# A change to a kernel

A Trainium2 kernel in Tile for eight cores. Each change is traced through the code before it is run; then its result is given, and at the end why.

## The inputs

From the reference program:

~~~python
D_MODEL = 1024
BATCH = 1
SEQ = 2048
DEPTH = 1
GDN_HEADS = 8
GDN_HEAD_DIM = 128
GDN_WIDTH = GDN_HEADS * GDN_HEAD_DIM
GDN_CONV = 4
CHUNK = 64
CONV_WIDTH = 1024
SHORT_CONV = 3
MIX_WIDTH = GDN_WIDTH + CONV_WIDTH
EPS = 1e-6
PROJ_SPLITS = (
    3 * GDN_WIDTH,
    GDN_WIDTH,
    GDN_HEADS,
    GDN_HEADS,
    CONV_WIDTH,
    CONV_WIDTH,
    CONV_WIDTH,
    CONV_WIDTH,
)
PROJ_WIDTH = sum(PROJ_SPLITS)
kernel_name = "hybrid_gdn_shortconv_block"
_drawn_inputs = setup_float32
def setup_float32(seed: int = 0) -> dict:
    key = jax.random.key(0)
    ks = jax.random.split(key, 12)
    f32 = jnp.float32
    x = jax.random.normal(ks[0], (BATCH, SEQ, D_MODEL), f32)
    norm_in_w = 1.0 + 0.02 * jax.random.normal(ks[1], (DEPTH, D_MODEL), f32)
    w_in = jax.random.normal(ks[2], (DEPTH, D_MODEL, PROJ_WIDTH), f32) * D_MODEL ** -0.5
    conv_qkv_w = jax.random.normal(ks[3], (DEPTH, GDN_CONV, 3 * GDN_WIDTH), f32) * GDN_CONV ** -0.5
    A_log = jnp.log(jax.random.uniform(ks[4], (DEPTH, GDN_HEADS), f32, minval=1.0, maxval=16.0))
    dt = jnp.exp(jax.random.uniform(ks[5], (DEPTH, GDN_HEADS), f32,
                                    minval=math.log(1e-3), maxval=math.log(1e-1)))
    dt_bias = dt + jnp.log(-jnp.expm1(-dt))
    gdn_norm_w = 1.0 + 0.02 * jax.random.normal(ks[6], (DEPTH, GDN_HEAD_DIM), f32)
    conv_w = jax.random.normal(ks[7], (DEPTH, SHORT_CONV, CONV_WIDTH), f32) * SHORT_CONV ** -0.5
    conv_b = 0.01 * jax.random.normal(ks[8], (DEPTH, CONV_WIDTH), f32)
    w_out = jax.random.normal(ks[9], (DEPTH, MIX_WIDTH, D_MODEL), f32) * MIX_WIDTH ** -0.5
    final_norm_w = 1.0 + 0.02 * jax.random.normal(ks[10], (D_MODEL,), f32)
    return {"x": x, "norm_in_w": norm_in_w, "w_in": w_in, "conv_qkv_w": conv_qkv_w,
            "A_log": A_log, "dt_bias": dt_bias, "gdn_norm_w": gdn_norm_w,
            "conv_w": conv_w, "conv_b": conv_b, "w_out": w_out,
            "final_norm_w": final_norm_w}
def setup_float32(seed=0):
    import zlib
    import numpy as np
    out = dict(_drawn_inputs(seed))
    spreads = {}
    factors = {'norm_in_w': 2.811, 'gdn_norm_w': 7.763, 'conv_b': 8.0, 'final_norm_w': 2.923}
    for name, (base, spread) in spreads.items():
        noise = np.random.default_rng([zlib.crc32(name.encode()), seed]).standard_normal(out[name].shape)
        drawn = base * np.exp(spread * noise) if base else spread * noise
        out[name] = jnp.asarray(drawn.astype(out[name].dtype))
    for name, factor in factors.items():
        out[name] = (out[name] * factor).astype(out[name].dtype)
    return out
def setup_inputs():
    return {k: jnp.asarray(v).astype(jnp.bfloat16) for k, v in setup_float32(0).items()}
~~~

## The kernel

This version passes the check below. Lines that stand in the diff are not repeated here, as marked.

~~~python
from concourse import mybir
import concourse.bass as bass
BF = mybir.dt.bfloat16
F32 = mybir.dt.float32
I32 = mybir.dt.int32
AF = mybir.ActivationFunctionType
OP = mybir.AluOpType
GROUPS = [list(range(8))]
EPS = 1e-6
def input_shard_spec():
    return {}
def bc(ap, axis, n):
    u = ap.unsqueeze(axis)
    shp = list(u.shape)
    shp[axis] = n
    return u.to_broadcast(shp)
def kernel(tc, ins, outs):
    nc = tc.nc
    out = outs[0]
    x = ins["x"][0]
    w_in = ins["w_in"][0].rearrange("(k p) c -> p k c", p=128)
    w_out = ins["w_out"][0].rearrange("(k p) c -> p k c", p=128)
    cq = ins["conv_qkv_w"][0]
    cw = ins["conv_w"][0]
    pid = nc.sync.partition_id()
    from contextlib import ExitStack
    with ExitStack() as es:
        cst = es.enter_context(tc.sbuf_pool(name="cst", bufs=1))
        big = es.enter_context(tc.sbuf_pool(name="big", bufs=4))
        wk = es.enter_context(tc.sbuf_pool(name="wk", bufs=2))
# ... lines 31 to 73 stand in the diff
        nc.vector.tensor_copy(out=ident[:], in_=identf[:])
        uincl = cst.tile([128, 128], F32, name="uincl")
        nc.vector.tensor_tensor(out=uincl[:], in0=ji[:], in1=ii[:], op=OP.is_le)
        lstr = cst.tile([128, 128], F32, name="lstr")
        nc.vector.tensor_tensor(out=lstr[:], in0=ji[:], in1=ii[:], op=OP.is_gt)
        uinb = cst.tile([128, 128], BF, name="uinb")
        nc.vector.tensor_copy(out=uinb[:], in_=uincl[:])
        ustr = cst.tile([128, 128], F32, name="ustr")
        nc.vector.tensor_tensor(out=ustr[:], in0=ji[:], in1=ii[:], op=OP.is_lt)
        xu = cst.tile([128, 128], F32, name="xu")
        nc.vector.tensor_tensor(out=xu[:], in0=xi[:], in1=ustr[:], op=OP.mult)
        onef = cst.tile([128, 128], F32, name="onef")
        nc.vector.memset(onef[:], 1.0)
        oneb = cst.tile([128, 1], BF, name="oneb")
        nc.vector.memset(oneb[:], 1.0)
        nh = cst.tile([128, 8], F32, name="nh")
# ... lines 90 to 95 stand in the diff
            nc.vector.tensor_scalar(out=t[:], in0=xu[:], scalar1=float(2 ** l), scalar2=None, op0=OP.is_ge)
            gl.append(t)
        msk = []
        for l in range(7):
            t = cst.tile([128, 128], BF, name=f"msk{l}")
            nc.vector.tensor_tensor(out=t[:], in0=gl[l][:], in1=gl[l + 1][:], op=OP.subtract)
            msk.append(t)
        E = []
        for l in range(1, 7):
# ... lines 105 to 127 stand in the diff
            nc.vector.reciprocal(out=rstd[:, h:h + 1], in_=rstd[:, h:h + 1])
            xs = wk.tile([128, 1024], BF, tag="yo", name="xs", bufs=1)
            nc.vector.tensor_scalar(out=xs[:], in0=xt[h][:], scalar1=rstd[:, h:h + 1], scalar2=None, op0=OP.mult)
            pt = ps.tile([128, 8, 128], BF, tag="g", name="pt")
            for kb in range(8):
# ... lines 133 to 143 stand in the diff
        pre = cst.tile([128, 2, 8], F32, name="pre")
        gsend = cst.tile([128, 8, 2, 2], F32, name="gsend")
        gall = cst.tile([128, 8, 2, 2], F32, name="gall")
        nc.vector.tensor_tensor(out=pre[:], in0=pg[:, :, 8:16], in1=bc(dtb[:], 1, 2), op=OP.add)
        nc.scalar.activation(out=pre[:], in_=pre[:], func=AF.Softplus)
        th = cst.tile([128, 2, 8], F32, name="th")
        nc.scalar.activation(out=th[:], in_=pg[:, :, 0:8], func=AF.Tanh, scale=0.5)
        nc.scalar.activation(out=negA[:], in_=alg[:], func=AF.Exp)
        nc.vector.tensor_scalar(out=gsend[:, :, :, 0].rearrange("p s h -> p h s"), in0=th[:], scalar1=0.5, scalar2=0.5, op0=OP.mult, op1=OP.add)
        nc.vector.scalar_tensor_tensor(out=gsend[:, :, :, 1].rearrange("p s h -> p h s"), in0=pre[:], scalar=-1.0, in1=bc(negA[:], 1, 2), op0=OP.mult, op1=OP.mult)
        with tc.collective(replica_groups=GROUPS, shared_outs=[gall[:]], sems=1, stream="gate") as cc:
# ... lines 155 to 160 stand in the diff
        nc.vector.tensor_copy(out=gv[:].rearrange("p (h r) -> p h r", h=2), in_=gall[:, :, :, 1].rearrange("p r h -> p h r"))
        pgc = ps.tile([128, 3, 16], F32, tag="g", name="pgc")
        mm(pgc[:, 0, :], uincl[:], gv[:])
        mm(pgc[:, 1, :], lstr[:], gv[:])
# ... lines 165 to 170 stand in the diff
            pd = ps.tile([128, 4, 128], F32, tag="g", name="pd")
            pe = ps.tile([128, 4, 128], F32, tag="lev", bufs=1, name="pe")
            for n in range(4):
                c = sb * 4 + n
                lg = wk.tile([128, 128], F32, name="lg")
# ... lines 176 to 297 stand in the diff
                for m in range(2):
# ... lines 299 to 306 stand in the diff
                pqm = ps.tile([128, 2, 2, 128], F32, tag="g", name="pqm")
                s2 = slice(n2 * 2, n2 * 2 + 2)
                for m in range(2):
                    n = n2 * 2 + m
# ... lines 311 to 429 stand in the diff
~~~

## The check

Each version is built for the chip and then run in the instruction-level simulator with its race detector on. The run must end, and the outputs must be finite and agree with the reference within bounds. A version can fail by a data race, a semaphore race, a deadlock, NaN or inf, wrong values, a read of memory that it has not written, or a refusal by the build. The simulator fills memory that was never written with NaN and refuses most reads of bytes that still belong to an earlier tile. Tile gives a tile its slot at its first write; tiles of one tag take their slots in the order in which the code first writes them, while other ready work may be reordered; a deadlock over slots is found when the kernel is built. The race detector takes semaphore waits and drains, with what follows from them, as order. Queue order serves between TensorE's matmuls and transposes, except in the row-tile case below; on another engine it does not order a compute instruction's write after an earlier compute instruction's read, whatever the distance. It also counts as data races, when nothing orders them, two engines on one PSUM bank and 32-partition quadrant, reads included; two matmuls from different row tiles of one tiling mode into one bank and quadrant; and two Pool instructions in which different Q7 cores both read or both write the same 16 partitions, the cores being counted from each operand's start partition. A wait on an engine's compute instruction covers its earlier compute instructions. Most reads of SBUF or PSUM bytes last written under another tensor's name are refused, padding included.

## Change 1, to the kernel above

~~~diff
--- before.py
+++ after.py
@@ -31,43 +31,37 @@
         ps = es.enter_context(tc.psum_pool(name="ps", bufs=2))
         def mm(o, l, r, start=True, stop=True, **kw):
             return nc.tensor.matmul(o, lhsT=l, rhs=r, start=start, stop=stop, **kw)
-        xt = [cst.tile([128, 1024], BF, name=f"xt{h}") for h in range(2)]
+        xt = [cst.tile([128, 1024], BF, name="xt0"), wk.tile([128, 1024], BF, tag="yt", name="xt1", bufs=1)]
         nc.sync.dma_start(out=xt[0][:], in_=x[bass.ds(pid * 128, 128), :])
         prm = cst.tile([32, 128], BF, name="prm")
         nc.vector.memset(prm[:], 0.0)
-        nc.sync.dma_start(out=prm[0:8, :], in_=ins["norm_in_w"][0].rearrange("(k p) -> k p", p=128))
+        prn = cst.tile([32, 128], BF, name="prn")
+        nc.vector.memset(prn[:], 0.0)
+        nc.scalar.dma_start(out=prn[0:8, :], in_=ins["norm_in_w"][0].rearrange("(k p) -> k p", p=128))
+        nc.scalar.dma_start(out=prn[8:9, :], in_=ins["gdn_norm_w"][:, :])
         wab = cst.tile([128, 8, 16], BF, name="wab")
-        nc.sync.dma_start(out=wab[:], in_=w_in[:, :, 4096:4112])
+        nc.scalar.dma_start(out=wab[:], in_=w_in[:, :, 4096:4112])
         dtb = cst.tile([128, 8], BF, name="dtb")
-        nc.sync.dma_start(out=dtb[:], in_=ins["dt_bias"][:, :].to_broadcast([128, 8]))
+        nc.scalar.dma_start(out=dtb[:], in_=ins["dt_bias"][:, :].to_broadcast([128, 8]))
         alg = cst.tile([128, 8], BF, name="alg")
-        nc.sync.dma_start(out=alg[:], in_=ins["A_log"][:, :].to_broadcast([128, 8]))
+        nc.scalar.dma_start(out=alg[:], in_=ins["A_log"][:, :].to_broadcast([128, 8]))
+        nc.sync.dma_start(out=xt[1][:], in_=x[bass.ds(pid * 128 + 1024, 128), :])
+        nc.sync.dma_start(out=prm[8:20, :], in_=cq[:, :].rearrange("j (b c) -> j b c", b=3)[:, :, bass.ds(pid * 128, 128)])
+        nc.sync.dma_start(out=prm[20:23, :], in_=cw[:, bass.ds(pid * 128, 128)])
+        nc.sync.dma_start(out=prm[23:24, :], in_=ins["conv_b"][:, bass.ds(pid * 128, 128)])
         COLS = [0, 1024, 2048, 3072, 6160, 5136, 4112, 7184]
         W = [cst.tile([128, 8, 128], BF, name=f"w{i}") for i in range(8)]
         def loadw(i):
-            nc.sync.dma_start(out=W[i][:], in_=w_in[:, :, bass.ds(pid * 128 + COLS[i], 128)])
+            return nc.sync.dma_start(out=W[i][:], in_=w_in[:, :, bass.ds(pid * 128 + COLS[i], 128)])
+        loadw(1)
         loadw(0)
-        loadw(1)
-        loadw(2)
-        nc.sync.dma_start(out=prm[8:20, :], in_=cq[:, :].rearrange("j (b c) -> j b c", b=3)[:, :, bass.ds(pid * 128, 128)])
-        nc.sync.dma_start(out=prm[20:23, :], in_=cw[:, bass.ds(pid * 128, 128)])
-        nc.sync.dma_start(out=prm[23:24, :], in_=ins["conv_b"][:, bass.ds(pid * 128, 128)])
-        nc.sync.dma_start(out=prm[24:25, :], in_=ins["gdn_norm_w"][:, :])
-        loadw(3)
-        nc.sync.dma_start(out=xt[1][:], in_=x[bass.ds(pid * 128 + 1024, 128), :])
-        for i in range(4, 8):
-            loadw(i)
-        fnw = cst.tile([128, 1024], BF, name="fnw")
-        nc.sync.dma_start(out=fnw[:], in_=ins["final_norm_w"][:].unsqueeze(0).to_broadcast([128, 1024]))
-        wo = cst.tile([128, 16, 1024], BF, name="wo")
-        for i in range(4):
-            nc.sync.dma_start(out=wo[:, 4 * i:4 * i + 4, :], in_=w_out[:, 4 * i:4 * i + 4, :])
         ji = cst.tile([128, 128], I32, name="ji")
         ii = cst.tile([128, 128], I32, name="ii")
         nc.gpsimd.iota(ji[:], [[0, 128]], base=0, channel_multiplier=1)
         nc.gpsimd.iota(ii[:], [[1, 128]], base=0, channel_multiplier=0)
         xi = cst.tile([128, 128], I32, name="xi")
         nc.vector.tensor_tensor(out=xi[:], in0=ji[:], in1=ii[:], op=OP.bitwise_xor)
+        pairi = cst.tile([128, 128], I32, name="pairi")
         identf = cst.tile([128, 128], F32, name="identf")
         nc.vector.tensor_tensor(out=identf[:], in0=ji[:], in1=ii[:], op=OP.is_equal)
         ident = cst.tile([128, 128], BF, name="ident")
@@ -90,6 +84,9 @@
         nc.vector.memset(nh[:], -0.5)
         epst = cst.tile([128, 1], F32, name="epst")
         nc.vector.memset(epst[:], EPS)
+        pair = cst.tile([128, 128], F32, name="pair")
+        nc.vector.tensor_single_scalar(out=pairi[:], in_=xi[:], scalar=63, op=OP.bitwise_and)
+        nc.vector.tensor_scalar(out=pair[:], in0=pairi[:], scalar1=0.0, scalar2=None, op0=OP.is_equal)
         gl = []
         for l in range(8):
             t = cst.tile([128, 128], BF, name=f"gge{l}")
@@ -105,23 +102,33 @@
             t = cst.tile([128, 4, 128], BF, name=f"E{l}")
             nc.gpsimd.tensor_copy(out=t[:], in_=bc(ident[:], 1, 4))
             E.append(t)
+        pn = ps.tile([128, 32], BF, tag="g", name="pn")
+        nc.tensor.transpose(pn[:], prn[:], ident[0:32, 0:32])
+        nw = cst.tile([128, 16], F32, name="nw")
+        nc.vector.tensor_copy(out=nw[:], in_=pn[:, 0:16])
+        gnw = nw[:, 8:9]
         pp = ps.tile([128, 32], BF, tag="g", name="pp")
         nc.tensor.transpose(pp[:], prm[:], ident[0:32, 0:32])
         par_t = cst.tile([128, 32], F32, name="par_t")
         nc.vector.tensor_copy(out=par_t[:], in_=pp[:])
-        nw = par_t[:, 0:8]
         def cqw(b, j):
             return par_t[:, 8 + j * 3 + b:9 + j * 3 + b]
         def cww(j):
             return par_t[:, 20 + j:21 + j]
         cbb = par_t[:, 23:24]
-        gnw = par_t[:, 24:25]
         ss = cst.tile([128, 2], F32, name="ss")
         rstd = cst.tile([128, 2], F32, name="rstd")
         mine = [cst.tile([128, 8, 128], BF, name=f"mine{h}") for h in range(2)]
         ev = [[big.tile([128, 8, 4, 128], BF, tag="big", name=f"ev{h}{g}") for g in range(2)] for h in range(2)]
         junk = cst.tile([128, 1024], BF, name="junk")
         pg = ps.tile([128, 2, 16], F32, tag="o", bufs=1, name="pg")
+        mine_inst = [[None, None], [None, None]]
+        def gather(h, g):
+            sl = slice(4 * g, 4 * g + 4)
+            with tc.collective(replica_groups=GROUPS, shared_outs=[ev[h][g][:]], sems=1, stream=f"ag{h}{g}") as cc:
+                (recv,) = cc.sems
+                inc = cc.remote_dma_broadcast_einops(ev[h][g][:].rearrange("p r k t -> p r (k t)"), mine[h][:, sl, :].rearrange("p k t -> p (k t)"), remote_sem=recv, repeat="R p f -> S p R f")
+                cc.wait_inc(recv, inc, acquire=[ev[h][g][:]])
         for h in range(2):
             nc.scalar.activation(out=junk[:], in_=xt[h][:], func=AF.Square, accum_out=ss[:, h:h + 1])
             nc.scalar.activation(out=rstd[:, h:h + 1], in_=ss[:, h:h + 1], func=AF.Sqrt, scale=1.0 / 1024, bias=epst[:])
@@ -133,11 +140,9 @@
                 nc.tensor.transpose(pt[:, kb, :], xs[:, kb * 128:(kb + 1) * 128], ident[:])
             for g in range(2):
                 sl = slice(4 * g, 4 * g + 4)
-                nc.vector.tensor_tensor(out=mine[h][:, sl, :], in0=pt[:, sl, :], in1=bc(nw[:, sl], 2, 128), op=OP.mult)
-                with tc.collective(replica_groups=GROUPS, shared_outs=[ev[h][g][:]], sems=1, stream=f"ag{h}{g}") as cc:
-                    (recv,) = cc.sems
-                    inc = cc.remote_dma_broadcast_einops(ev[h][g][:].rearrange("p r k t -> p r (k t)"), mine[h][:, sl, :].rearrange("p k t -> p (k t)"), remote_sem=recv, repeat="R p f -> S p R f")
-                    cc.wait_inc(recv, inc, acquire=[ev[h][g][:]])
+                mine_inst[h][g] = nc.vector.tensor_tensor(out=mine[h][:, sl, :], in0=pt[:, sl, :], in1=bc(nw[:, sl], 2, 128), op=OP.mult)
+                if h == 0:
+                    gather(h, g)
             for kb in range(8):
                 mm(pg[:, h, :], mine[h][:, kb, :], wab[:, kb, :], start=(kb == 0), stop=(kb == 7))
         negA = cst.tile([128, 8], F32, name="negA")
@@ -155,6 +160,27 @@
             (recv,) = cc.sems
             inc = cc.remote_dma_broadcast_einops(gall[:].rearrange("p r h k -> p r (h k)"), gsend[:].rearrange("p r h k -> p r (h k)"), remote_sem=recv, rearrange="R P S F -> S P R F")
             cc.wait_inc(recv, inc, acquire=[gall[:]])
+        gather(1, 0)
+        gather(1, 1)
+        def after(inst, dep):
+            tc.add_manual_dep(inst.ins, dep.ins.name, mybir.DependencyInfo(mybir.DependencyClass.Sync, mybir.DependencyReason.DATA), reason="order")
+        after(loadw(2), mine_inst[0][1])
+        loadw(3)
+        after(loadw(4), mine_inst[1][1])
+        for i in range(5, 8):
+            loadw(i)
+        fnw = cst.tile([128, 1024], BF, name="fnw")
+        nc.sync.dma_start(out=fnw[:], in_=ins["final_norm_w"][:].unsqueeze(0).to_broadcast([128, 1024]))
+        fnw2 = cst.tile([128, 512], BF, name="fnw2")
+        xr = [cst.tile([128, 512], BF, name=f"xr{q}") for q in range(2)]
+        for hf in range(2):
+            pr, sl = slice(hf * 64, hf * 64 + 64), slice(hf * 512, hf * 512 + 512)
+            nc.sync.dma_start(out=fnw2[pr, :], in_=ins["final_norm_w"][sl].unsqueeze(0).to_broadcast([64, 512]))
+            for q in range(2):
+                nc.sync.dma_start(out=xr[q][pr, :], in_=x[bass.ds(pid * 64 + 1024 + q * 512, 64), sl])
+        wo = cst.tile([128, 16, 1024], BF, name="wo")
+        for i in range(4):
+            nc.sync.dma_start(out=wo[:, 4 * i:4 * i + 4, :], in_=w_out[:, 4 * i:4 * i + 4, :])
         beta = cst.tile([128, 16], F32, name="beta")
         gv = cst.tile([128, 16], F32, name="gv")
         nc.vector.tensor_copy(out=beta[:].rearrange("p (h r) -> p h r", h=2), in_=gall[:, :, :, 0].rearrange("p r h -> p h r"))
@@ -165,6 +191,7 @@
         mm(pgc[:, 2, :], onef[:], gv[:])
         eg3 = cst.tile([128, 3, 16], F32, name="eg3")
         nc.scalar.activation(out=eg3[:], in_=pgc[:], func=AF.Exp)
+        last_exp = [None]
         DT = cst.tile([128, 16, 128], BF, name="DT")
         EGB = cst.tile([128, 16, 128], BF, name="EGB")
         for sb in range(4):
@@ -176,122 +203,160 @@
                 nc.vector.tensor_scalar(out=lg[:], in0=lstr[:], scalar1=gv[:, c:c + 1], scalar2=None, op0=OP.mult)
                 mm(pd[:, n, :], lg[:], uincl[:])
                 mm(pe[:, n, :], gv[:, c:c + 1].to_broadcast([128, 128]), uincl[:])
-            dtmp = wk.tile([128, 4, 128], BF, name="dtmp")
+            dtmp = wk.tile([128, 4, 128], BF, tag="sq", name="dtmp")
             nc.scalar.activation(out=dtmp[:], in_=pd[:], func=AF.Exp)
-            nc.scalar.activation(out=EGB[:, sb * 4:sb * 4 + 4, :], in_=pe[:], func=AF.Exp)
+            last_exp[0] = nc.scalar.activation(out=EGB[:, sb * 4:sb * 4 + 4, :], in_=pe[:], func=AF.Exp)
             nc.vector.tensor_tensor(out=DT[:, sb * 4:sb * 4 + 4, :], in0=dtmp[:], in1=bc(uinb[:], 1, 4), op=OP.mult)
         Sf = cst.tile([128, 128], F32, name="Sf")
-        mixo = [cst.tile([128, 8, 128], BF, name=f"mixo{h}") for h in range(2)]
-        mixc = [cst.tile([128, 8, 128], BF, name=f"mixc{h}") for h in range(2)]
-        allo = [cst.tile([128, 8, 128], BF, name=f"allo{h}") for h in range(2)]
-        allc = [cst.tile([128, 8, 128], BF, name=f"allc{h}") for h in range(2)]
-        def proj(blk, sb, bufs=2):
+        NT = [128, 64, 64]
+        mixo = [cst.tile([128, 8, NT[q]], BF, name=f"mixo{q}") for q in range(3)]
+        mixc = [cst.tile([128, 8, NT[q]], BF, name=f"mixc{q}") for q in range(3)]
+        allo = [cst.tile([128, 8, NT[q]], BF, name=f"allo{q}") for q in range(3)]
+        allc = [cst.tile([128, 8, NT[q]], BF, name=f"allc{q}") for q in range(3)]
+        def mixslice(m, sb):
+            if sb < 2:
+                t = m[0][:, sb * 4:sb * 4 + 4, :]
+            else:
+                t = m[sb - 1][:]
+            return t.rearrange("p s t -> p (s t)")
+        def proj(blk, sb, res):
             h, r0 = sb // 2, (sb % 2) * 4
             p = ps.tile([128, 512], F32, tag="proj", name="pj")
+            res.append(p)
             for kb in range(8):
                 mm(p[:], W[blk][:, kb, :], ev[h][kb // 4][:, r0:r0 + 4, kb % 4, :], start=(kb == 0), stop=(kb == 7))
-            return p
+                if kb % 2 == 1:
+                    yield
         prevP = [None, None, None]
+        prevC = [None]
         Sb_prev = [None]
-        def gdn(sb):
-            h = sb // 2
-            E_ = E
-            cs = slice(sb * 4, sb * 4 + 4)
-            kq = wk.tile([128, 4, 2, 128], BF, name="kq")
-            kT = wk.tile([128, 4, 128], BF, name="kT")
-            vT = wk.tile([128, 4, 128], BF, name="vT", bufs=1)
+        st = [dict() for _ in range(4)]
+        def genA(sb):
+            d = st[sb]
+            kq = d["kq"] = wk.tile([128, 4, 2, 128], BF, name="kq")
+            kT = d["kT"] = wk.tile([128, 4, 128], BF, name="kT")
+            vT = d["vT"] = wk.tile([128, 4, 128], BF, name="vT", bufs=1)
             dst = [kq[:, :, 1, :], kT[:], vT[:]]
             for b in (1, 0, 2):
-                p = proj(b, sb)
+                r = []
+                yield from proj(b, sb, r)
                 P = wk.tile([128, 515], BF, name=f"P{b}")
                 if sb == 0:
                     nc.gpsimd.memset(P[:, 0:3], 0.0)
                 else:
                     nc.gpsimd.tensor_copy(out=P[:, 0:3], in_=prevP[b][:, 512:515])
                 prevP[b] = P
-                nc.scalar.activation(out=P[:, 3:515], in_=p[:], func=AF.Copy)
+                nc.scalar.activation(out=P[:, 3:515], in_=r[0][:], func=AF.Copy)
                 t = [wk.tile([128, 512], BF, name=f"t{j}") for j in range(4)]
                 for j in range(4):
                     nc.vector.tensor_scalar(out=t[j][:], in0=P[:, j:j + 512], scalar1=cqw(b, j), scalar2=None, op0=OP.mult)
+                    if j % 2 == 1:
+                        yield
                 nc.vector.tensor_tensor(out=t[0][:], in0=t[0][:], in1=t[1][:], op=OP.add)
                 nc.vector.tensor_tensor(out=t[2][:], in0=t[2][:], in1=t[3][:], op=OP.add)
+                yield
                 nc.vector.tensor_tensor(out=t[0][:], in0=t[0][:], in1=t[2][:], op=OP.add)
-                nc.scalar.activation(out=dst[b], in_=t[0][:].rearrange("p (n t) -> p n t", n=4), func=AF.Silu)
+                act = nc.scalar.activation(out=dst[b], in_=t[0][:].rearrange("p (n t) -> p n t", n=4), func=AF.Silu)
+                if sb == 0 and b == 1:
+                    tc.add_manual_dep(act.ins, last_exp[0].ins.name, mybir.DependencyInfo(mybir.DependencyClass.NoSync, mybir.DependencyReason.DATA), reason="table")
+                yield
+        def genZ(sb):
+            r = []
+            yield from proj(3, sb, r)
+            sz = st[sb]["sz"] = wk.tile([128, 512], BF, name="sz")
+            nc.scalar.activation(out=sz[:], in_=r[0][:], func=AF.Silu)
+            yield
+        def par(t, l, odd):
+            b = 2 ** l
+            return t.rearrange("p n (m e b) -> p n m e b", e=2, b=b)[:, :, :, odd, :]
+        def genB(sb):
+            d = st[sb]
+            kq, kT, vT = d["kq"], d["kT"], d["vT"]
+            cs = slice(sb * 4, sb * 4 + 4)
             qT = kq[:, :, 1, :]
             k2 = wk.tile([128, 4, 128], BF, tag="sq", name="k2")
             q2 = wk.tile([128, 4, 128], BF, tag="sq", name="q2")
             nc.scalar.activation(out=k2[:], in_=kT[:], func=AF.Square)
-            nc.scalar.activation(out=q2[:], in_=qT, func=AF.Square)
+            nc.gpsimd.tensor_tensor(out=q2[:], in0=qT, in1=qT, op=OP.mult)
+            qd = wk.tile([128, 4, 128], BF, name="qd")
+            nc.gpsimd.tensor_tensor(out=qd[:], in0=qT, in1=EGB[:, cs, :], op=OP.mult)
+            yield
             pss = ps.tile([128, 8], F32, tag="g", name="pss")
             for n in range(4):
                 mm(pss[:, n:n + 1], k2[:, n, :], oneb[:])
                 mm(pss[:, 4 + n:5 + n], q2[:, n, :], oneb[:])
-            sk = wk.tile([128, 8], F32, name="sk")
-            nc.vector.tensor_scalar(out=sk[:], in0=pss[:], scalar1=EPS, scalar2=None, op0=OP.add)
+            sq = wk.tile([128, 4], F32, name="sqq")
+            nc.vector.tensor_scalar(out=sq[:], in0=pss[:, 4:8], scalar1=EPS, scalar2=128.0 * 128.0 * EPS, op0=OP.add, op1=OP.mult)
+            sk = wk.tile([128, 4], F32, name="sk")
+            nc.vector.tensor_scalar(out=sk[:], in0=pss[:, 0:4], scalar1=EPS, scalar2=None, op0=OP.add)
             rk = wk.tile([128, 4], F32, name="rk")
-            nc.gpsimd.tensor_tensor(out=rk[:], in0=sk[:, 0:4], in1=nh[:, 0:4], op=OP.pow)
-            cv = wk.tile([128, 4], F32, name="cv")
+            nc.gpsimd.tensor_tensor(out=rk[:], in0=sk[:], in1=nh[:, 0:4], op=OP.pow)
+            vk = wk.tile([128, 4, 2, 128], BF, name="vk")
+            UAK = wk.tile([128, 4, 3, 128], BF, name="UAK")
+            yield
+            rc = wk.tile([128, 4], F32, name="rc")
+            nc.vector.reciprocal(out=rc[:], in_=sk[:])
             cn = wk.tile([128, 4], F32, name="cn")
             cnb = wk.tile([128, 4], BF, name="cnb")
             ce = wk.tile([128, 4], F32, name="ce")
+            cv = wk.tile([128, 4], F32, name="cv")
+            nc.vector.scalar_tensor_tensor(out=cnb[:], in0=rc[:], scalar=-1.0, in1=beta[:, cs], op0=OP.mult, op1=OP.mult)
+            pcb = ps.tile([128, 4, 128], F32, tag="g", name="pcb")
+            for n in range(4):
+                mm(pcb[:, n, :], cnb[:, n:n + 1].to_broadcast([128, 128]), ident[:])
+            nc.vector.scalar_tensor_tensor(out=cn[:], in0=rc[:], scalar=-1.0, in1=beta[:, cs], op0=OP.mult, op1=OP.mult)
+            nc.vector.tensor_tensor(out=ce[:], in0=cn[:], in1=eg3[:, 0, cs], op=OP.mult)
+            yield
+            nc.vector.tensor_tensor(out=kq[:, :, 0, :], in0=pcb[:], in1=kT[:], op=OP.mult)
             nc.vector.tensor_tensor(out=cv[:], in0=rk[:], in1=beta[:, cs], op=OP.mult)
-            nc.vector.scalar_tensor_tensor(out=cn[:], in0=rk[:], scalar=-1.0, in1=cv[:], op0=OP.mult, op1=OP.mult)
-            nc.vector.tensor_copy(out=cnb[:], in_=cn[:])
-            nc.vector.tensor_tensor(out=ce[:], in0=cn[:], in1=eg3[:, 0, cs], op=OP.mult)
-            ptk = ps.tile([128, 2, 4, 128], BF, tag="g", name="ptk")
-            for n in range(4):
-                nc.tensor.transpose(ptk[:, 0, n, :], kT[:, n, :], ident[:])
-            for n in range(4):
-                nc.tensor.transpose(ptk[:, 1, n, :], vT[:, n, :], ident[:])
-            vk = wk.tile([128, 4, 2, 128], BF, name="vk")
-            UAK = wk.tile([128, 4, 3, 128], BF, name="UAK")
-            nc.vector.tensor_tensor(out=UAK[:, :, 2, :], in0=ptk[:, 0], in1=bc(eg3[:, 1, cs], 2, 128), op=OP.mult)
-            nc.vector.tensor_tensor(out=vk[:, :, 1, :], in0=ptk[:, 0], in1=bc(ce[:], 2, 128), op=OP.mult)
-            nc.vector.tensor_tensor(out=vk[:, :, 0, :], in0=ptk[:, 1], in1=bc(cv[:], 2, 128), op=OP.mult)
-            pcb = ps.tile([128, 4, 128], F32, tag="g", name="pcb")
-            for n in range(4):
-                mm(pcb[:, n, :], cnb[:, n:n + 1].to_broadcast([128, 128]), ident[:])
-            nc.vector.tensor_tensor(out=kq[:, :, 0, :], in0=pcb[:], in1=kT[:], op=OP.mult)
+            yield
             for n2 in range(2):
                 pkk = ps.tile([128, 2, 2, 128], F32, tag="g", name="pkk")
                 for m in range(2):
                     n = n2 * 2 + m
                     mm(pkk[:, m], kT[:, n, :], kq[:, n])
                 nc.vector.tensor_tensor(out=UAK[:, n2 * 2:n2 * 2 + 2, 0:2, :], in0=pkk[:], in1=bc(DT[:, sb * 4 + n2 * 2:sb * 4 + n2 * 2 + 2, :], 2, 2), op=OP.mult)
-            Um = []
-            for l in range(7):
-                u = wk.tile([128, 4, 128], BF, name=f"Um{l}", bufs=1)
-                nc.gpsimd.tensor_tensor(out=u[:], in0=UAK[:, :, 0, :], in1=bc(msk[l][:], 1, 4), op=OP.mult)
-                Um.append(u)
+                yield
+            Um = [wk.tile([128, 4, 128], BF, name=f"Um{l}", bufs=1) for l in range(7)]
             R = wk.tile([128, 4, 128], BF, name="R")
             T = wk.tile([128, 4, 128], BF, name="T")
+            nc.vector.tensor_tensor(out=Um[0][:], in0=UAK[:, :, 0, :], in1=bc(msk[0][:], 1, 4), op=OP.mult)
             nc.vector.tensor_tensor(out=R[:], in0=Um[0][:], in1=bc(ident[:], 1, 4), op=OP.add)
+            for l in range(1, 7):
+                nc.gpsimd.tensor_tensor(out=Um[l][:], in0=UAK[:, :, 0, :], in1=bc(msk[l][:], 1, 4), op=OP.mult)
+            yield
             nc.vector.transpose(out=T[:].rearrange("p a b -> p (a b)"), in_=R[:].rearrange("p a b -> p (a b)"))
-            def par(t, l, odd):
-                b = 2 ** l
-                nb = 128 // (2 * b)
-                return t.rearrange("p n (m e b) -> p n m e b", e=2, b=b)[:, :, :, odd, :]
+            ptk = ps.tile([128, 2, 4, 128], BF, tag="g", name="ptk")
+            for n in range(4):
+                nc.tensor.transpose(ptk[:, 0, n, :], kT[:, n, :], ident[:])
+                nc.tensor.transpose(ptk[:, 1, n, :], vT[:, n, :], ident[:])
+            yield
+            for n in range(4):
+                nc.scalar.activation(out=UAK[:, n, 2, :], in_=ptk[:, 0, n, :], func=AF.Copy, scale=eg3[:, 1, sb * 4 + n:sb * 4 + n + 1])
+                nc.scalar.activation(out=vk[:, n, 1, :], in_=ptk[:, 0, n, :], func=AF.Copy, scale=ce[:, n:n + 1])
+                nc.scalar.activation(out=vk[:, n, 0, :], in_=ptk[:, 1, n, :], func=AF.Copy, scale=cv[:, n:n + 1])
+                if n % 2 == 1:
+                    yield
             for l in range(1, 7):
                 b = 2 ** l
                 nb = 64 // b
-                Et = E_[l - 1]
+                Et = E[l - 1]
                 pe_ = ps.tile([128, 4, nb, b], F32, tag="lev", bufs=1, name="pe_")
                 for n in range(4):
                     mm(pe_[:, n], Um[l][:, n, :], par(T[:], l, 0)[:, n])
-                idb = ident[:].rearrange("p (m e b) -> p m e b", e=2, b=b)[:, :, 0, :]
-                if nb == 1:
-                    nc.vector.tensor_tensor(out=Et[:, :, 0:64], in0=pe_[:, :, 0, :], in1=bc(ident[:, 0:64], 1, 4), op=OP.add)
-                else:
-                    for n in range(4):
-                        nc.vector.tensor_tensor(out=par(Et[:], l, 0)[:, n], in0=pe_[:, n], in1=idb, op=OP.add)
+                idb = bc(ident[:].rearrange("p (m e b) -> p m e b", e=2, b=b)[:, :, 0, :], 1, 4)
+                nc.vector.tensor_tensor(out=par(Et[:], l, 0), in0=pe_[:], in1=idb, op=OP.add)
+                yield
                 ptr = ps.tile([128, 2, 4, nb, b], F32, tag="levtr", bufs=1, name="ptr")
                 for n in range(4):
-                    mm(ptr[:, 0, n], Et[:, n, :], par(R[:], l, 1)[:, n])
                     if l < 6:
                         mm(ptr[:, 1, n], R[:, n, :], par(Et[:], l, 0)[:, n])
-                nc.scalar.activation(out=par(R[:], l, 1).rearrange("p n m b -> p (n m) b"), in_=ptr[:, 0].rearrange("p n m b -> p (n m) b"), func=AF.Copy)
+                for n in range(4):
+                    mm(ptr[:, 0, n], Et[:, n, :], par(R[:], l, 1)[:, n])
                 if l < 6:
                     nc.scalar.activation(out=par(T[:], l, 0).rearrange("p n m b -> p (n m) b"), in_=ptr[:, 1].rearrange("p n m b -> p (n m) b"), func=AF.Copy)
+                nc.scalar.activation(out=par(R[:], l, 1).rearrange("p n m b -> p (n m) b"), in_=ptr[:, 0].rearrange("p n m b -> p (n m) b"), func=AF.Copy)
+                yield
             uw = wk.tile([128, 4, 2, 128], BF, name="uw")
             for n2 in range(2):
                 puw = ps.tile([128, 2, 2, 128], F32, tag="g", name="puw")
@@ -299,8 +364,7 @@
                     n = n2 * 2 + m
                     mm(puw[:, m], R[:, n, :], vk[:, n])
                 nc.scalar.activation(out=uw[:, n2 * 2:n2 * 2 + 2], in_=puw[:], func=AF.Copy)
-            qd = wk.tile([128, 4, 128], BF, name="qd")
-            nc.vector.tensor_tensor(out=qd[:], in0=qT, in1=EGB[:, cs, :], op=OP.mult)
+                yield
             QP = wk.tile([128, 4, 128], BF, name="QP")
             MT = wk.tile([128, 4, 128], BF, name="MT")
             for n2 in range(2):
@@ -311,119 +375,169 @@
                     mm(pqm[:, m], uw[:, n, 1, :], UAK[:, n, 1:3, :])
                 nc.vector.tensor_tensor(out=QP[:, s2, :], in0=pqm[:, :, 0, :], in1=qd[:, s2, :], op=OP.add)
                 nc.scalar.activation(out=MT[:, s2, :], in_=pqm[:, :, 1, :], func=AF.Copy)
+                yield
+            d.update(sq=sq, UAK=UAK, uw=uw, QP=QP, MT=MT)
+        def genC(sb):
+            d = st[sb]
+            UAK, uw, QP, MT = d["UAK"], d["uw"], d["QP"], d["MT"]
             po = ps.tile([128, 4, 128], F32, tag="o", bufs=1, name="po")
             for n in range(4):
                 c = sb * 4 + n
                 Sb = Sb_prev[0]
+                if c < 15:
+                    pS = ps.tile([128, 128], F32, tag="S", bufs=1, name="pS")
+                    mm(pS[:], UAK[:, n, 2, :], uw[:, n, 0, :], start=True, stop=(c == 0))
+                    Sn = wk.tile([128, 128], BF, name="Sn")
+                    if c == 0:
+                        nc.vector.tensor_copy(out=Sn[:], in_=pS[:])
+                        nc.vector.tensor_copy(out=Sf[:], in_=pS[:])
+                    else:
+                        mm(pS[:], MT[:, n, :], Sb[:], start=False, stop=True)
+                        nc.vector.scalar_tensor_tensor(out=Sn[:], in0=Sf[:], scalar=eg3[:, 2, c:c + 1], in1=pS[:], op0=OP.mult, op1=OP.add)
+                        nc.vector.scalar_tensor_tensor(out=Sf[:], in0=Sf[:], scalar=eg3[:, 2, c:c + 1], in1=pS[:], op0=OP.mult, op1=OP.add)
+                    Sb_prev[0] = Sn
                 mm(po[:, n, :], uw[:, n, 0, :], UAK[:, n, 1, :], start=True, stop=(c == 0))
                 if c > 0:
                     mm(po[:, n, :], Sb[:], QP[:, n, :], start=False, stop=True)
-                if c == 15:
-                    break
-                pS = ps.tile([128, 128], F32, tag="S", bufs=1, name="pS")
-                mm(pS[:], UAK[:, n, 2, :], uw[:, n, 0, :], start=True, stop=(c == 0))
-                Sn = wk.tile([128, 128], BF, name="Sn")
-                if c == 0:
-                    nc.vector.tensor_copy(out=Sn[:], in_=pS[:])
-                    nc.vector.tensor_copy(out=Sf[:], in_=pS[:])
-                else:
-                    mm(pS[:], MT[:, n, :], Sb[:], start=False, stop=True)
-                    nc.vector.scalar_tensor_tensor(out=Sn[:], in0=Sf[:], scalar=eg3[:, 2, c:c + 1], in1=pS[:], op0=OP.mult, op1=OP.add)
-                    nc.vector.scalar_tensor_tensor(out=Sf[:], in0=Sf[:], scalar=eg3[:, 2, c:c + 1], in1=pS[:], op0=OP.mult, op1=OP.add)
-                Sb_prev[0] = Sn
-            pz = proj(3, sb)
-            sz = wk.tile([128, 4, 128], BF, name="sz")
-            nc.scalar.activation(out=sz[:].rearrange("p a b -> p (a b)"), in_=pz[:], func=AF.Silu)
+                yield
+            sz = d["sz"]
             o2 = wk.tile([128, 4, 128], BF, tag="sq", name="o2")
             nc.scalar.activation(out=o2[:], in_=po[:], func=AF.Square)
-            oz = wk.tile([128, 4, 128], BF, name="oz", bufs=1)
-            nc.vector.scalar_tensor_tensor(out=oz[:].rearrange("p a b -> p (a b)"), in0=po[:].rearrange("p a b -> p (a b)"), scalar=gnw, in1=sz[:].rearrange("p a b -> p (a b)"), op0=OP.mult, op1=OP.mult)
-            pso = ps.tile([128, 4], F32, tag="g", name="pso")
+            oz = wk.tile([128, 512], BF, name="oz", bufs=1)
+            nc.vector.scalar_tensor_tensor(out=oz[:], in0=po[:].rearrange("p a b -> p (a b)"), scalar=gnw, in1=sz[:], op0=OP.mult, op1=OP.mult)
+            yield
+            pso = ps.tile([128, 8], F32, tag="g", name="pso")
             for n in range(4):
                 mm(pso[:, n:n + 1], o2[:, n, :], oneb[:])
             mo = wk.tile([128, 4], F32, name="mo")
-            nc.vector.tensor_scalar(out=mo[:], in0=sk[:, 4:8], scalar1=128.0 * 128.0 * EPS, scalar2=None, op0=OP.mult)
-            nc.vector.tensor_tensor(out=mo[:], in0=pso[:], in1=mo[:], op=OP.add)
+            nc.vector.tensor_tensor(out=mo[:], in0=pso[:, 0:4], in1=d["sq"][:], op=OP.add)
+            yield
             ro = wk.tile([128, 4], F32, name="ro")
             nc.gpsimd.tensor_tensor(out=ro[:], in0=mo[:], in1=nh[:, 0:4], op=OP.pow)
             rob = wk.tile([128, 4], BF, name="rob")
             nc.vector.tensor_scalar(out=rob[:], in0=ro[:], scalar1=float(128.0 ** 0.5), scalar2=None, op0=OP.mult)
-            pro = ps.tile([128, 4, 128], F32, tag="g", name="pro")
-            for n in range(4):
-                mm(pro[:, n, :], rob[:, n:n + 1].to_broadcast([128, 128]), ident[:])
-            s0 = (sb % 2) * 4
-            nc.vector.tensor_tensor(out=mixo[h][:, s0:s0 + 4, :], in0=pro[:], in1=oz[:], op=OP.mult)
-        prevC = [None]
-        def convb(sb):
-            h = sb // 2
-            s0 = (sb % 2) * 4
-            ph = proj(4, sb)
+            yield
+            pro = ps.tile([128, 512], F32, tag="g", name="pro")
+            for n in range(4):
+                mm(pro[:, n * 128:n * 128 + 128], rob[:, n:n + 1].to_broadcast([128, 128]), ident[:])
+            nc.vector.tensor_tensor(out=mixslice(mixo, sb), in0=pro[:], in1=oz[:], op=OP.mult)
+            yield
+            if sb > 0:
+                a2a(allo[sb - 1], mixo[sb - 1], f"ao{sb}")
+        def genD(sb):
+            r = []
+            yield from proj(4, sb, r)
             hc = wk.tile([128, 512], BF, name="hc", bufs=1)
-            nc.scalar.activation(out=hc[:], in_=ph[:], func=AF.Copy)
-            pc = proj(5, sb)
+            nc.scalar.activation(out=hc[:], in_=r[0][:], func=AF.Copy)
+            yield from proj(5, sb, r)
             C = wk.tile([128, 514], BF, name="C")
             if sb == 0:
                 nc.gpsimd.memset(C[:, 0:2], 0.0)
             else:
                 nc.gpsimd.tensor_copy(out=C[:, 0:2], in_=prevC[0][:, 512:514])
             prevC[0] = C
-            nc.vector.tensor_tensor(out=C[:, 2:514], in0=pc[:], in1=hc[:], op=OP.mult)
-            t = [wk.tile([128, 512], BF, tag=f"t{j}", name=f"ct{j}") for j in range(3)]
+            nc.vector.tensor_tensor(out=C[:, 2:514], in0=r[1][:], in1=hc[:], op=OP.mult)
+            yield
+            t = [wk.tile([128, 512], BF, name=f"ct{j}", tag=f"t{j}") for j in range(3)]
             nc.vector.tensor_scalar(out=t[0][:], in0=C[:, 0:512], scalar1=cww(0), scalar2=cbb, op0=OP.mult, op1=OP.add)
             nc.vector.tensor_scalar(out=t[1][:], in0=C[:, 1:513], scalar1=cww(1), scalar2=None, op0=OP.mult)
+            yield
             nc.vector.tensor_scalar(out=t[2][:], in0=C[:, 2:514], scalar1=cww(2), scalar2=None, op0=OP.mult)
             nc.vector.tensor_tensor(out=t[0][:], in0=t[0][:], in1=t[1][:], op=OP.add)
+            yield
             nc.vector.tensor_tensor(out=t[0][:], in0=t[0][:], in1=t[2][:], op=OP.add)
-            pb = proj(6, sb)
+            yield from proj(6, sb, r)
             y = wk.tile([128, 512], BF, name="y", bufs=1)
-            nc.vector.tensor_tensor(out=y[:], in0=pb[:], in1=t[0][:], op=OP.mult)
-            pzc = proj(7, sb)
-            szc = wk.tile([128, 512], BF, name="szc")
-            nc.scalar.activation(out=szc[:], in_=pzc[:], func=AF.Silu)
-            nc.vector.tensor_tensor(out=mixc[h][:, s0:s0 + 4, :].rearrange("p a b -> p (a b)"), in0=y[:], in1=szc[:], op=OP.mult)
+            nc.vector.tensor_tensor(out=y[:], in0=r[2][:], in1=t[0][:], op=OP.mult)
+            yield from proj(7, sb, r)
+            szc = wk.tile([128, 512], BF, name="szc", bufs=1)
+            nc.scalar.activation(out=szc[:], in_=r[3][:], func=AF.Silu)
+            nc.vector.tensor_tensor(out=mixslice(mixc, sb), in0=y[:], in1=szc[:], op=OP.mult)
+            yield
+            if sb > 0:
+                a2a(allc[sb - 1], mixc[sb - 1], f"ac{sb}")
         def a2a(dst, src, name):
             with tc.collective(replica_groups=GROUPS, shared_outs=[dst[:]], sems=1, stream=name) as cc:
                 (recv,) = cc.sems
                 inc = cc.remote_dma_broadcast_einops(dst[:], src[:], remote_sem=recv, rearrange="R P S F -> S P R F")
                 cc.wait_inc(recv, inc, acquire=[dst[:]])
-        def outproj(h):
-            yt = wk.tile([128, 1024], F32, name="yt", bufs=1)
+        def send_out(og, yo, name):
+            with tc.collective(replica_groups=GROUPS, shared_outs=[og[:]], sems=1, stream=name) as cc:
+                (recv,) = cc.sems
+                inc = cc.remote_dma_broadcast_einops(og[:], yo, remote_sem=recv, repeat="R p f -> S p R f")
+                cc.wait_inc(recv, inc, acquire=[og[:]])
+        def rms_scale(total_ap):
+            s2 = wk.tile([128, 1], F32, name="s2")
+            nc.vector.tensor_scalar(out=s2[:], in0=total_ap, scalar1=1.0 / 1024, scalar2=EPS, op0=OP.mult, op1=OP.add)
+            s3 = wk.tile([128, 1], F32, name="s3")
+            nc.gpsimd.tensor_tensor(out=s3[:], in0=s2[:], in1=nh[:, 0:1], op=OP.pow)
+            return s3
+        def genO0():
+            yt = wk.tile([128, 1024], F32, tag="yt", name="yt", bufs=1)
             for hf in range(2):
                 p = ps.tile([128, 512], F32, tag="proj", name="pout")
                 sl = slice(hf * 512, hf * 512 + 512)
-                for r in range(8):
-                    mm(p[:], allc[h][:, r, :], wo[:, 8 + r, sl], start=(r == 0), stop=False)
-                for r in range(8):
-                    mm(p[:], allo[h][:, r, :], wo[:, r, sl], start=False, stop=(r == 7))
-                nc.vector.tensor_tensor(out=yt[:, sl], in0=p[:], in1=xt[h][:, sl], op=OP.add)
+                for r in range(16):
+                    src = allc[0] if r < 8 else allo[0]
+                    mm(p[:], src[:, r % 8, :], wo[:, (r + 8) % 16, sl], start=(r == 0), stop=(r == 15))
+                    if r % 2 == 1:
+                        yield
+                nc.vector.tensor_tensor(out=yt[:, sl], in0=p[:], in1=xt[0][:, sl], op=OP.add)
+                yield
             s1 = wk.tile([128, 1], F32, name="s1")
-            jk = junk
-            nc.scalar.activation(out=jk[:], in_=yt[:], func=AF.Square, accum_out=s1[:])
-            s2 = wk.tile([128, 1], F32, name="s2")
-            nc.vector.tensor_scalar(out=s2[:], in0=s1[:], scalar1=1.0 / 1024, scalar2=EPS, op0=OP.mult, op1=OP.add)
-            s3 = wk.tile([128, 1], F32, name="s3")
-            nc.gpsimd.tensor_tensor(out=s3[:], in0=s2[:], in1=nh[:, 0:1], op=OP.pow)
+            nc.scalar.activation(out=junk[:], in_=yt[:], func=AF.Square, accum_out=s1[:])
+            s3 = rms_scale(s1[:])
+            yield
             yo = wk.tile([128, 1024], BF, tag="yo", name="yo", bufs=1)
-            nc.vector.scalar_tensor_tensor(out=yo[:], in0=yt[:], scalar=s3[:], in1=fnw[:], op0=OP.mult, op1=OP.mult)
             for hf in range(2):
                 sl = slice(hf * 512, hf * 512 + 512)
-                og = big.tile([128, 8, 512], BF, tag="big", name=f"og{h}{hf}")
-                with tc.collective(replica_groups=GROUPS, shared_outs=[og[:]], sems=1, stream=f"og{h}{hf}") as cc:
-                    (recv,) = cc.sems
-                    inc = cc.remote_dma_broadcast_einops(og[:], yo[:, sl], remote_sem=recv, repeat="R p f -> S p R f")
-                    cc.wait_inc(recv, inc, acquire=[og[:]])
-                nc.sync.dma_start(out=out[0, h * 1024:(h + 1) * 1024, sl].rearrange("(r p) d -> p r d", p=128), in_=og[:])
-        gdn(0)
-        gdn(1)
-        a2a(allo[0], mixo[0], "ao0")
-        gdn(2)
-        gdn(3)
-        a2a(allo[1], mixo[1], "ao1")
-        convb(0)
-        convb(1)
-        a2a(allc[0], mixc[0], "ac0")
-        outproj(0)
-        convb(2)
-        convb(3)
-        a2a(allc[1], mixc[1], "ac1")
-        outproj(1)
+                nc.vector.scalar_tensor_tensor(out=yo[:, sl], in0=yt[:, sl], scalar=s3[:], in1=fnw[:, sl], op0=OP.mult, op1=OP.mult)
+                og = big.tile([128, 8, 512], BF, tag="big", name=f"og{hf}")
+                send_out(og, yo[:, sl], f"og{hf}")
+                nc.sync.dma_start(out=out[0, 0:1024, sl].rearrange("(r p) d -> p r d", p=128), in_=og[:])
+                yield
+        def genO(q):
+            p = ps.tile([128, 512], F32, tag="proj", name="pout")
+            for src, base in ((allc[q], 8), (allo[q], 0)):
+                for r in range(8):
+                    for hf in range(2):
+                        mm(p[hf * 64:hf * 64 + 64, :], src[:, r, :], wo[:, base + r, hf * 512:hf * 512 + 512], start=(base == 8 and r == 0), stop=(base == 0 and r == 7))
+                    if r % 2 == 1:
+                        yield
+            yt = wk.tile([128, 512], F32, tag="yt", name="yt2", bufs=1)
+            nc.vector.tensor_tensor(out=yt[:], in0=p[:], in1=xr[q - 1][:], op=OP.add)
+            s1 = wk.tile([128, 1], F32, name="s1")
+            nc.scalar.activation(out=junk[:, 0:512], in_=yt[:], func=AF.Square, accum_out=s1[:])
+            yield
+            pt1 = ps.tile([128, 1], F32, tag="g", name="pt1")
+            mm(pt1[:], pair[:], s1[:])
+            s3 = rms_scale(pt1[:])
+            yield
+            yo = wk.tile([128, 512], BF, tag="yo", name="yo2", bufs=1)
+            nc.vector.scalar_tensor_tensor(out=yo[:], in0=yt[:], scalar=s3[:], in1=fnw2[:], op0=OP.mult, op1=OP.mult)
+            og = big.tile([128, 8, 512], BF, tag="big", name=f"ogq{q}")
+            send_out(og, yo[:], f"ogq{q}")
+            for hf in range(2):
+                nc.sync.dma_start(out=out[0, 512 + q * 512:1024 + q * 512, hf * 512:hf * 512 + 512].rearrange("(r p) d -> p r d", p=64), in_=og[hf * 64:hf * 64 + 64, :, :])
+            yield
+        def run(*gens):
+            live = [[g, 0, n] for g, n in gens]
+            while live:
+                live.sort(key=lambda e: (e[1] + 0.5) / e[2])
+                e = live[0]
+                try:
+                    next(e[0])
+                    e[1] += 1
+                except StopIteration:
+                    live.remove(e)
+        def seq(*gs):
+            for g in gs:
+                yield from g
+        nA, nZ, nB, nC, nD, nO0, nO = 27, 5, 26, 8, 23, 21, 11
+        run((genA(0), nA))
+        run((genB(0), nB), (seq(genA(1), genZ(0), genD(0)), nA + nZ + nD))
+        run((genB(1), nB), (genC(0), nC), (seq(genA(2), genZ(1), genD(1)), nA + nZ + nD))
+        run((genB(2), nB), (genC(1), nC), (seq(genA(3), genZ(2), genD(2)), nA + nZ + nD))
+        run((genB(3), nB), (genC(2), nC), (seq(genZ(3), genD(3), genO0()), nZ + nD + nO0))
+        run((genC(3), nC), (genO(1), nO))
+        run((genO(2), nO))
~~~

### Trace

1. Hunks, in order.
- Loads: `xt[1]` moves to `wk` tag "yt". New `prn`, `pairi`, `pair`. Some DMAs move to the scalar queue. `loadw` returns its instruction.
- Parameters: `pn` (tag "g") gives `nw` and `gnw`.
- Gathers: h=1 is delayed behind "gate". `after` adds manual dependencies. New `fnw2`, `xr`.
- `dtmp` takes tag "sq". `mixo/mixc/allo/allc` become three tiles of 128, 64 and 64 tokens.
- `gdn` splits into generators genA, genZ, genB, genC; `convb` becomes genD; `outproj` becomes genO0 and genO; `run` interleaves them.

2. Parameter rows. `prn[0:8]` and `prn[8:9]` are DMA-written over a memset of all 32 rows, so the transpose into `pn` reads only written bytes. `nw` copies columns 0..15; column 8 is gdn_norm_w by head dim, so `gnw = nw[:, 8:9]` is right. `prm` is still memset, and rows 8..23 are loaded at the indices `cqw`, `cww` and `cbb` use. The DMAs on `nc.scalar` carry no `pid`, which comes from `nc.sync.partition_id()`; every pid-dependent load stays on sync.

3. Slot "yt", bufs=1. First writes in code order: `xt1` (DMA), `yt` in genO0, `yt2` for q=1, `yt2` for q=2. Is `xt[1]` read after `yt` takes the slot? Its only printed readers are the Square and the `xs` scale at h=1; genO0 adds `xt[0]`, genO adds `xr[q - 1]`. `yt` is written in both halves before the Square reads it. No stale name is read.

4. Tag "big", four slots. First writes are gather(0,0), (0,1), then (1,0), (1,1), the order of `ev`. `og0` and `og1` reuse ev00 and ev01, whose last readers are the sb=1 projections: genA(1) in the second run and genZ(1), genD(1) in the third. `og0` comes in the fifth. `ogq1` and `ogq2` reuse ev10 and ev11, last read by genZ(3) and genD(3), traced before genO0 and genO. The order is sound, and each remote write names `shared_outs=[og[:]]`.

5. Manual dependencies. `after(loadw(2), mine_inst[0][1])` and `after(loadw(4), mine_inst[1][1])` make a later DMA wait on an earlier VectorE product, which does not depend on W[2] or W[4]. The NoSync edge from the first Silu to `last_exp[0]` points back in trace order on one engine. No cycle forms.

6. Does interleaving break a one-slot tag? `vT` has bufs=1. In the second run genA(1) has 27 of 55 steps, and writes `vT` near step 27, when genB(0) is near step 13; genB reads the old `vT` in the `ptk` transposes at its step 8. The reads are traced first and need nothing from genA(1). `kq`, `UAK`, `uw`, `QP`, `MT` have two slots: at run 4, genB(2) takes those of sb=0, whose genC(0) ended in run 3. `sz(0)` is written in run 2 and read in run 3. `sz(3)` is written in run 5 and read in run 6.

7. Tag "sq" runs dtmp ×4, k2, q2, then k2(1), q2(1), o2(0), and so on. Each reader (`DT`, `pss`, `pso`) follows its writer without needing a later "sq" tile. Tag "g" is shared by genB and genC: `pcb` and `ptk` stay live across a yield. Their readers need `kT`, `ce`, `cv`, `eg3`, none behind a later "g" tile. "proj" is only used in one sequential stream at a time. PSUM totals g 2, proj 2, lev, levtr, o, S: eight banks.

8. genB algebra. Old cn = -rk·(rk·beta); new is -beta/sk via `reciprocal`, equal. `sq` is (Σq²+EPS)·16384·EPS, the old `mo` term. `UAK[:, n, 2]`, `vk[:, n, 1]` and `vk[:, n, 0]` are now scaled by ScalarE with [128,1] F32 pointers, which the Trainium skill's ScalarE page describes as a per-partition scale. `q2` and `qd` run on Pool with all operands in SBUF starting at partition 0, so no Q7 core crosses another's partitions.

9. The level loop. The merged add has operands [128,4,nb,b]; `idb` has free steps (0, 2b, 1): three free dims, as does `bc(DT[...], 2, 2)` with (128, 0, 1). At l=1 that is 4×32×2; at l=6, 4×1×64 covers columns 0..63. `ptr[:, 1]` reads R before R's odd half is rewritten, as it must; at l=6 `ptr[:, 1]` is neither written nor read. Both ACT copies come after all eight matmuls in the trace, and Tile's bank tracking orders them.

10. genC. At c the `pS` group opens and closes before the `po` group; they are in different banks. `Sn(c)` takes the slot of Sn(c-2), whose last reader is `po` at c-1. Each `po[:, n]` start clears bits only after the preceding column's group has been issued. At c=15 `pS` is skipped and `po` still accumulates `Sb`. The state tile `Sf` keeps its order: Sn reads it, then it is updated.

11. Token mapping. sb=2 writes `mixo[1]` as 8×64: slot s holds tokens 1024+64s+t. The all-to-all gives rank s those tokens; `xr[0]` loads rows `pid*64 + 1024`, and the output for q=1 writes rows 1024..1535 with p=64. q=2 gives 1536..2047. `a2a(allo[sb - 1], ...)` at sb=1 sends index 0 after both genC(0) and genC(1); genO0 follows in run 5. genO(1) needs genC(2) and genD(2); genO(2) needs genC(3) and genD(3); all are traced earlier.

12. genO's PSUM. Two groups interleave in one bank: partitions 0..63 and 64..127. Does the second `start` wipe the first? The Trainium skill's PSUM page clears bits per bank and written 32-partition quadrants; M=64 covers quadrants 0-1 and 2-3 exactly, so the groups stay independent. K is 128 for both, so these are column tiles, not different row tiles. The first matmul of each half is base 8, r=0; the last is base 0, r=7.

13. Row norm. `xi & 63 == 0` holds for i=j and i=j^64, so `pair` sums both 512-column halves of a token. `pt1` is F32 from F32 operands; `rms_scale` reads it on VectorE, while Pool sees only SBUF `s2`. `fnw2` and `xr` are written on both partition halves. `og[hf*64:...]` goes to columns hf·512. All 512 columns of yo2 are written.

14. Space. Added: `prn` 0.25, `pairi` and `pair` 1, `fnw2` 1, `xr` 2 KiB, and small tiles. Removed: `xt1` 2, `dtmp` 2, one `szc` 1 KiB. The sum shrinks slightly.

15. Weighing. No fault was found. The riskiest access is genO's half-bank accumulation, closed by `p[hf * 64:hf * 64 + 64, :]` falling on quadrant bounds. Residual doubts are the integer immediate in `tensor_single_scalar` and an unforeseen slot cycle among interleaved generators. The forecast is that it passes.

Verdict before the run: it passes the check (chance of passing: 80 in 100).

### Result

The version passed the check.

## Why change 1 passed

A near version deadlocked:

~~~text
concourse.bass_interp.DeadlockException: Deadlock detected!
Tile o2_1097 (needed by I-1098, InstActivation from kernel.py::405) is waiting for a slot of tag 'sq' of pool 'wk' (bufs=2); all of that tag's slots are held by q2_530, q2_868.
Tile ogq1_2158 (needed by I-2160, InstRemoteDMABroadcastHostgenTriggerAnt from kernel.py::467) is waiting for a slot of tag 'big' of pool 'big' (bufs=4); all of that tag's slots are held by ev10_225, ev11_226, og0_2018, og1_2026.
Tile qd_1675 (needed by I-1676, InstTensorTensor from kernel.py::282) is waiting for a slot of tag 'qd' (without tag= or offset=, a tile's tag is its name) of pool 'wk' (bufs=2); all of that tag's slots are held by qd_1271, qd_871.
[cut]
~~~

From that version to this one (the hunks that bear on the fault; 2 others are left out):

~~~diff
--- before.py
+++ after.py
@@ -281,11 +281,11 @@
             qd = wk.tile([128, 4, 128], BF, name="qd")
             nc.gpsimd.tensor_tensor(out=qd[:], in0=qT, in1=EGB[:, cs, :], op=OP.mult)
-            ptk = ps.tile([128, 2, 4, 128], BF, tag="g", name="ptk")
-            for n in range(4):
-                nc.tensor.transpose(ptk[:, 0, n, :], kT[:, n, :], ident[:])
             yield
             pss = ps.tile([128, 8], F32, tag="g", name="pss")
             for n in range(4):
                 mm(pss[:, n:n + 1], k2[:, n, :], oneb[:])
+                mm(pss[:, 4 + n:5 + n], q2[:, n, :], oneb[:])
+            sq = wk.tile([128, 4], F32, name="sqq")
+            nc.vector.tensor_scalar(out=sq[:], in0=pss[:, 4:8], scalar1=EPS, scalar2=128.0 * 128.0 * EPS, op0=OP.add, op1=OP.mult)
             sk = wk.tile([128, 4], F32, name="sk")
             nc.vector.tensor_scalar(out=sk[:], in0=pss[:, 0:4], scalar1=EPS, scalar2=None, op0=OP.add)
@@ -377,8 +377,8 @@
                 nc.scalar.activation(out=MT[:, s2, :], in_=pqm[:, :, 1, :], func=AF.Copy)
                 yield
-            d.update(q2=q2, UAK=UAK, uw=uw, QP=QP, MT=MT)
+            d.update(sq=sq, UAK=UAK, uw=uw, QP=QP, MT=MT)
         def genC(sb):
             d = st[sb]
-            UAK, uw, QP, MT, q2 = d["UAK"], d["uw"], d["QP"], d["MT"], d["q2"]
+            UAK, uw, QP, MT = d["UAK"], d["uw"], d["QP"], d["MT"]
             po = ps.tile([128, 4, 128], F32, tag="o", bufs=1, name="po")
             for n in range(4):
@@ -410,8 +410,6 @@
             for n in range(4):
                 mm(pso[:, n:n + 1], o2[:, n, :], oneb[:])
-                mm(pso[:, 4 + n:5 + n], q2[:, n, :], oneb[:])
             mo = wk.tile([128, 4], F32, name="mo")
-            nc.vector.tensor_scalar(out=mo[:], in0=pso[:, 4:8], scalar1=EPS, scalar2=128.0 * 128.0 * EPS, op0=OP.add, op1=OP.mult)
-            nc.vector.tensor_tensor(out=mo[:], in0=pso[:, 0:4], in1=mo[:], op=OP.add)
+            nc.vector.tensor_tensor(out=mo[:], in0=pso[:, 0:4], in1=d["sq"][:], op=OP.add)
             yield
             ro = wk.tile([128, 4], F32, name="ro")
~~~

The easiest place to break is tag "sq" in pool `wk`, which `dtmp`, `k2`, `q2` and `o2` share with two slots. In the third run, genB(1) is traced beside genC(0), so after the four `dtmp` tiles the order of first writes is k2(0), q2(0), k2(1), q2(1), o2(0).

The passing code ends the life of `q2` inside genB: `mm(pss[:, 4 + n:5 + n], q2[:, n, :], oneb[:])`. In place of `q2`, the small tile `sq`, with its own tag "sqq", goes on to genC through `d.update(sq=sq, ...)`. Both slots are then free without any later "sq" tile.

The near version put `q2` in `d.update` and read it after `o2`, in the `pso` loop. The message shows the result: `o2_1097` waits while `q2_530` and `q2_868` hold both slots. These are likely q2(0) and q2(1). The q2(0) slot needs the last `pso` matmul on `q2`. That matmul stands among the `o2` matmuls into the same `pso` tile, so it likely waits behind `o2`. The q2(1) slot waits for genC(1), which is later still. The waits on `ogq1_2158` and `qd_1675` are likely downstream.

The rule comes from the check text and the message: a tile gets its slot at its first write, in code order within its tag, and must wait for a holder to be released.

On a chip. No chip run of this version is shown, and a pass in the simulator leaves that open.

The trace in hindsight. The forecast was right. Step 7 decided it: each "sq" reader "follows its writer without needing a later "sq" tile", which is what the near version broke. It asserts this without showing which generators' tiles are live together.

Step 6 is false for one name: "`kq`, `UAK`, `uw`, `QP`, `MT` have two slots: at run 4, genB(2) takes those of sb=0". The `kq` of sb=2 is first written by genA(2), in the third run. Its predecessor's last readers are in genB(0), in the second run, so the conclusion stands. Step 6 also takes the weights given to `run` for step counts: the printed genA yields 24 times, eight per `b`, and genD 20 times, so genA(1) does not have 27 steps. It writes `vT` in its 24th step, when genB(0) has taken 11 of its 26; that is still after genB's step 8, so the order holds.

The result settles step 15's doubts for the check: the builder accepted `tensor_single_scalar`, and no slot cycle arose. No step rested on left-out lines.

To carry over. When a kernel is split into interleaved generators, list every tile of each shared tag in order of first write, and check that no tile finds all of that tag's slots held by tiles whose last reads stand behind it. Passing a small reduced result under its own tag, as `sq` does, keeps the larger tile's life inside one generator.
